# A change to a kernel

A Trainium2 kernel in Tile. Each change is traced through the code before it is run; then its result is given, and at the end why.

## The inputs

From the reference program:

~~~python
D_MODEL = 1024
BATCH = 1
SEQ = 256
DEPTH = 2
DEC_BATCH = 8
DEC_SEQ = 4
PAST_LEN = 2048
PAGE_SIZE = 128
HEAD_DIM = 64
A_WIDTH = D_MODEL // 2
N_HEADS = A_WIDTH // HEAD_DIM
DECAY_LORA = max(32, int(round(1.8 * D_MODEL ** 0.5 / 32)) * 32)
AAA_LORA = max(32, int(round(1.8 * D_MODEL ** 0.5 / 32)) * 32)
GATE_LORA = max(32, int(round(0.6 * D_MODEL ** 0.8 / 32)) * 32)
A_PROJ = 3 * A_WIDTH + DECAY_LORA + AAA_LORA + GATE_LORA
A_SPLITS = (A_WIDTH, 2 * A_WIDTH, 3 * A_WIDTH, 3 * A_WIDTH + DECAY_LORA, 3 * A_WIDTH + DECAY_LORA + AAA_LORA)
GN_EPS = 64e-5
POOL_WINDOWS = (2, 4, 8, 16)
N_POOL_GROUPS = len(POOL_WINDOWS)
B_WIDTH = D_MODEL // 2
POOL_GW = B_WIDTH // N_POOL_GROUPS
POOL_HIST = max(POOL_WINDOWS) - 1
P_TOTAL = A_PROJ + B_WIDTH
D_FF = 256 * ((8 * D_MODEL // 3 + 255) // 256)
N_SUB = 3
NORM_EPS = 1e-6
kernel_name = "rwkv7_pool_gated_hybrid_step"
_drawn_inputs = setup_inputs
def setup_inputs(seed: int = 0) -> dict:
    key = jax.random.key(seed)
    ks = iter(jax.random.split(key, 48))
    def nrm(shape, scale):
        return jax.random.normal(next(ks), shape, jnp.float32) * scale
    D = D_MODEL
    return {
        "x_prompt": nrm((BATCH, SEQ, D), 1.0),
        "x_sample": nrm((DEC_BATCH, DEC_SEQ, D), 1.0),
        "state_wkv": nrm((DEPTH, DEC_BATCH, N_HEADS, HEAD_DIM, HEAD_DIM), 0.3),
        "state_shift": nrm((DEPTH, DEC_BATCH, 1, A_PROJ), 1.0),
        "state_pool": nrm((DEPTH, DEC_BATCH, POOL_HIST, B_WIDTH), 1.0),
        "c_prompt": nrm((BATCH, D), 1.0),
        "c_sample": nrm((DEC_BATCH, D), 1.0),
        "norm_g": 1.0 + nrm((DEPTH, N_SUB, D), 0.05),
        "w_mod": nrm((DEPTH, D, 3 * N_SUB * D), 0.5 * D ** -0.5),
        "b_mod": nrm((DEPTH, 3 * N_SUB * D), 0.02),
        "w_ffn_in": nrm((DEPTH, 2, D, 2 * D_FF), D ** -0.5),
        "w_ffn_out": nrm((DEPTH, 2, D_FF, D), D_FF ** -0.5),
        "w_in": nrm((DEPTH, D, P_TOTAL), D ** -0.5),
        "mu_shift": jax.random.uniform(next(ks), (DEPTH, A_PROJ), jnp.float32),
        "w0": -1.0 + nrm((DEPTH, A_WIDTH), 1.0),
        "w2": nrm((DEPTH, DECAY_LORA, A_WIDTH), DECAY_LORA ** -0.5),
        "a0": nrm((DEPTH, A_WIDTH), 0.5),
        "a2": nrm((DEPTH, AAA_LORA, A_WIDTH), AAA_LORA ** -0.5),
        "g2": nrm((DEPTH, GATE_LORA, A_WIDTH), GATE_LORA ** -0.5),
        "k_k": 0.85 + nrm((DEPTH, A_WIDTH), 0.05),
        "k_a": 1.0 + nrm((DEPTH, A_WIDTH), 0.05),
        "r_k": nrm((DEPTH, N_HEADS, HEAD_DIM), 0.1),
        "ln_x_w": 1.0 + nrm((DEPTH, A_WIDTH), 0.05),
        "ln_x_b": nrm((DEPTH, A_WIDTH), 0.02),
        "w_pool": nrm((DEPTH, N_POOL_GROUPS, POOL_GW, POOL_GW), POOL_GW ** -0.5),
        "pool_scale": 1.0 + nrm((DEPTH, B_WIDTH), 0.1),
        "w_br_a": nrm((DEPTH, A_WIDTH, D), A_WIDTH ** -0.5),
        "w_br_b": nrm((DEPTH, B_WIDTH, D), B_WIDTH ** -0.5),
        "w_gate": nrm((DEPTH, D, 2 * D), D ** -0.5),
        "b_gate": nrm((DEPTH, 2 * D), 0.02),
        "w_out": nrm((DEPTH, D, D), D ** -0.5),
        "final_g": 1.0 + nrm((D,), 0.05),
    }
def setup_inputs(seed=0):
    import zlib
    import numpy as np
    out = dict(_drawn_inputs(seed))
    spreads = {}
    factors = {'ln_x_w': 8.0, 'ln_x_b': 21.539, 'b_gate': 8.0, 'pool_scale': 2.992}
    for name, (base, spread) in spreads.items():
        noise = np.random.default_rng([zlib.crc32(name.encode()), seed]).standard_normal(out[name].shape)
        drawn = base * np.exp(spread * noise) if base else spread * noise
        out[name] = __import__('jax').numpy.asarray(drawn.astype(out[name].dtype))
    for name, factor in factors.items():
        out[name] = (out[name] * factor).astype(out[name].dtype)
    return out
~~~

## The kernel

This version passes the check below. Parts that the changes do not touch are left out, as marked.

~~~python
import math
from contextlib import ExitStack
import numpy as np
import concourse.bass as bass
import concourse.tile as tile
from concourse import mybir
F32 = mybir.dt.float32
F32R = mybir.dt.float32r
AF = mybir.ActivationFunctionType
ALU = mybir.AluOpType
AX = mybir.AxisListType
PSUM = bass.MemoryType.PSUM
P = 128
D = 1024
KD = 8
TP = 256
NB = 8
TS = 4
NS = NB * TS
NT = TP + NS
DEPTH = 2
H = 8
HP = 4
CH = 64
NCH = TP // CH
DFF = 2816
KF = DFF // P
A_PROJ = 1824
NPA = 15
HIST = 15
WINDOWS = (2, 4, 8, 16)
PEXT = HIST + TP + NB * (HIST + TS)
SEXT = 1 + TP + NB * (TS + 1)
NC9 = 1 + NB
GN_EPS = 64e-5
NORM_EPS = 1e-6
C_DECAY = math.exp(-0.5)
IN_TILES = (
    [("la", 12)] + [("k", 4 + i) for i in range(4)] + [("r", i) for i in range(4)]
    + [("v", 8 + i) for i in range(4)] + [("gl", 13), ("gl", 14)]
    + [("pool", 15 + i) for i in range(4)]
)
SLOT = 16
STRIP = 8
def ffn_order(l, f):
    o = [("fi", l, f, m, k) for k in range(KD) for m in (0, KF, 1, KF + 1)]
    for j in range(2, KF):
        for m in (j, KF + j):
            o += [("fi", l, f, m, k) for k in range(KD)]
    o += [("fo", l, f, m, k) for m in range(KD) for k in range(KF)]
    return o
def mixer_order(l):
    o = [("in", l, 0, m, k) for k in range(KD) for m in range(4)]
    o += [("in", l, 0, m, k) for m in range(4, len(IN_TILES)) for k in range(KD)]
    for m in range(KD):
        o += [("ga", l, 0, KD + m, k) for k in range(KD)]
        o += [("bb", l, 0, m, k) for k in range(4)]
    o += [("ga", l, 0, m, k) for m in range(KD) for k in range(KD)]
    o += [("ba", l, 0, m, k) for m in range(KD) for k in range(4)]
    for h in range(2):
        o += [("wo", l, 0, m, k) for k in range(KD) for m in range(4 * h, 4 * h + 4)]
    return o
def weight_order():
    o = []
    for l in range(DEPTH):
        o += ffn_order(l, 0) + mixer_order(l) + ffn_order(l, 1)
    return o
PARAMS = [("norm_g", 24), ("b_mod", 72), ("mu", 15), ("w0", 4), ("a0", 4), ("k_k", 4), ("k_a", 4),
# ... lines 69 to 73 left out
NPAR = _o
CONSTS = [("ident", 128), ("bones", 128), ("cm", 128), ("ones", 128), ("hsel", 32), ("hb", 512),
# ... lines 76 to 81 left out
NCST = _o
def make_consts():
    c = np.zeros((P, NCST), np.float32)
    def put(name, a):
        o, w = COFF[name]
        c[: a.shape[0], o:o + w] = a.reshape(a.shape[0], w)
    p = np.arange(P)
    put("ident", np.eye(P, dtype=np.float32))
    same = (p[:, None] // 64 == p[None, :] // 64).astype(np.float32)
    put("bones", same)
    put("cm", np.eye(P, dtype=np.float32) - same / 64.0)
# ... lines 93 to 101 left out
    s, t = p % 64, np.arange(64)
    put("maskp", np.stack([s[:, None] < t, s[:, None] <= t], 1).astype(np.float32))
    s, t = p % 32, np.arange(32)
    blk = s[:, None] // TS == t // TS
    put("masks", np.stack([blk & (s[:, None] < t), blk & (s[:, None] <= t)], 1).astype(np.float32))
    put("bmask", ((p % 32)[:, None] // TS == np.arange(NB)).astype(np.float32))
    put("id32", ((p % 32)[:, None] == np.arange(32)).astype(np.float32))
    put("sel", ((p % 32)[:, None] == np.arange(NC9)).astype(np.float32))
    sc = np.ones(NT, np.float32)
    sc[0:TP:CH] = 0.0
# ... lines 112 to 115 left out
    put("eps", np.full((P, 1), NORM_EPS, np.float32))
    put("gneps", np.full((P, 1), GN_EPS, np.float32))
    return c
class Kernel:
    def __init__(self, ctx, tc, io):
        self.ctx, self.tc, self.nc, self.io = ctx, tc, tc.nc, io
        self.order = weight_order()
        self.wpos = 0
        self.nstrips = len(self.order) // STRIP
        self.raw, self.hl = {}, {}
        self.next_slot, self.next_split = 0, 0
        self.psn = 0
        self.fill = []
    def pool(self, name, bufs=1, **kw):
        return self.ctx.enter_context(self.tc.tile_pool(name=name, bufs=bufs, **kw))
    def load_slot(self):
        s = self.next_slot
        if s * SLOT >= len(self.order):
            return
        t = self.p_raw.tile([P, SLOT * P], F32, tag="raw", name=f"raw{s}")
        self.nc.sync.dma_start(out=t, in_=self.io["wflat"][s])
        self.raw[s] = t
        self.next_slot += 1
    def split_strip(self):
        j = self.next_split
        if j >= self.nstrips:
            return
        s, o = divmod(j * STRIP, SLOT)
        while self.next_slot <= s:
            self.load_slot()
        src = self.raw[s][:, o * P:(o + STRIP) * P]
        wh = self.p_hl.tile([P, STRIP * P], F32R, tag="wh", name=f"wh{j}")
        wl = self.p_hl.tile([P, STRIP * P], F32R, tag="wl", name=f"wl{j}")
        self.nc.scalar.copy(wh, src)
        self.nc.vector.tensor_tensor(out=wl, in0=src, in1=wh.bitcast(F32), op=ALU.subtract)
        self.hl[j] = (wh, wl)
        self.next_split += 1
        if o + STRIP == SLOT:
            del self.raw[s]
            self.load_slot()
    def weight(self, key):
        assert self.order[self.wpos] == key, (self.order[self.wpos], key)
        j, o = divmod(self.wpos, STRIP)
        while self.next_split <= min(j + self.AHEAD, self.nstrips - 1):
            self.split_strip()
        for x in [x for x in self.hl if x < j]:
            del self.hl[x]
        self.wpos += 1
        wh, wl = self.hl[j]
        return wh[:, o * P:(o + 1) * P], wl[:, o * P:(o + 1) * P]
    def mm3(self, ps, key, xh, xl, start, stop):
        wh, wl = self.weight(key)
        mm = self.nc.tensor.matmul
        mm(ps, wh, xh, start=start, stop=False)
        mm(ps, wh, xl, start=False, stop=False)
        mm(ps, wl, xh, start=False, stop=stop)
    def ps_mm(self):
        return self.p_mm.tile([P, 512], F32, tag="mm", name="psmm")
    def ps_wk(self):
        return self.p_wk.tile([P, 512], F32, tag="wk", name="pswk")
    def ps_any(self):
        self.psn += 1
        return self.ps_mm() if self.psn % 2 else self.ps_wk()
    def cst(self, name, rows=P):
        o, w = COFF[name]
        return self.consts[:rows, o:o + w]
    def par(self, l, name, i=None):
        o, w = POFF[name]
        if i is None:
            return self.params[l][:, o:o + w]
        return self.params[l][:, o + i:o + i + 1]
    def run_fill(self, n=1):
        for _ in range(n):
            while self.fill:
                try:
                    next(self.fill[0])
                    break
                except StopIteration:
                    self.fill.pop(0)
            else:
                return
    def drain_fill(self):
        while self.fill:
            self.run_fill()
    def load_mod(self, l, nb):
        t = []
        for h in range(2):
            m = self.p_raw.tile([P, 4, 512], F32, tag="raw", name=f"modw{l}_{nb}_{h}")
            self.nc.sync.dma_start(out=m, in_=self.io["wmod"][l, nb, h])
            t.append(m)
        return t
    def mod_rows(self, l, nb):
        nc = self.nc
        w = self.load_mod(l, nb)
        ps = self.ps_mm()
        for k in range(KD):
            q = k % 4
            nc.tensor.matmul(ps[32 * q:32 * q + 32, :], self.csilu[:, k, :], w[k // 4][:, k % 4, :],
                             start=(k < 4), stop=(k >= 4))
        rows = self.p_rows.tile([P, 512], F32, tag="rows", name="rows")
        nc.vector.tensor_copy(rows, ps)
        return rows
    def mod_cols(self, l, nb, rows):
        nc = self.nc
        ps = self.ps_mm()
        for j in range(4):
            nc.tensor.matmul(ps[:, 9 * j:9 * j + 9], rows[:, 128 * j:128 * j + 128], self.cst("sel"),
                             start=True, stop=True)
        o = POFF["b_mod"][0] + 4 * nb
        nc.vector.tensor_tensor(
            out=self.mod[l][:, 4 * nb:4 * nb + 4, :], in0=ps[:, 0:36].rearrange("p (j c) -> p j c", j=4),
            in1=self.params[l][:, o:o + 4].unsqueeze(2).to_broadcast([P, 4, NC9]), op=ALU.add)
        if nb % 2 == 0:
            return
        slot = nb // 2
        m = self.mod[l][:, 8 * slot:8 * slot + 8, :]
        if slot in (1, 4, 7):
            g = self.par(l, "norm_g")[:, 8 * (slot // 3):8 * (slot // 3) + 8]
            nc.vector.scalar_tensor_tensor(
                out=m, in0=m, scalar=1.0, in1=g.unsqueeze(2).to_broadcast([P, 8, NC9]),
                op0=ALU.add, op1=ALU.mult)
        elif slot in (2, 8):
            nc.vector.tensor_scalar(m, m, 0.5, None, op0=ALU.mult)
    def mod_stream(self, l, blocks):
        prev = None
        for nb in blocks:
            rows = self.mod_rows(l, nb)
            yield
            if prev is not None:
                self.mod_cols(l, *prev)
                yield
            prev = (nb, rows)
        self.mod_cols(l, *prev)
        yield
    def square(self, k):
        nc = self.nc
        x = self.x[:, k, :]
        if k == 0:
            self.ss = self.p_nrm.tile([P, NT], F32, tag="ss", name="ss")
            nc.gpsimd.tensor_tensor(out=self.ss, in0=x, in1=x, op=ALU.mult)
        elif k < KD - 1:
            t = self.p_nrm.tile([P, NT], F32, tag="sq", name="sq")
            nc.gpsimd.tensor_tensor(out=t, in0=x, in1=x, op=ALU.mult)
            nc.gpsimd.tensor_tensor(out=self.ss, in0=self.ss, in1=t, op=ALU.add)
        else:
            self.sq7 = self.p_nrm.tile([P, NT], F32, tag="sq7", name="sq7")
            nc.scalar.activation(out=self.sq7, in_=x, func=AF.Square)
    def rstd(self):
        nc = self.nc
        ps = self.ps_any()
        nc.tensor.matmul(ps[:, :NT], self.cst("ones"), self.ss, start=True, stop=False)
        nc.tensor.matmul(ps[:, :NT], self.cst("ones"), self.sq7, start=False, stop=True)
        r = self.p_nrm.tile([P, NT], F32, tag="rstd", name="rstd")
        nc.scalar.activation(out=r, in_=ps[:, :NT], func=AF.Sqrt, scale=1.0 / D, bias=self.cst("eps"))
        nc.vector.reciprocal(out=r, in_=r)
        return r
    def bc(self, m):
        return m[:, 1:NC9].unsqueeze(2).to_broadcast([P, NB, TS])
    def smp(self, ap):
        return ap.rearrange("p (b t) -> p b t", b=NB)
    def modnorm(self, l, sub):
        nc = self.nc
        r = self.rstd()
        uh = self.p_u.tile([P, KD, NT], F32R, tag="uh", name="uh")
        ul = self.p_u.tile([P, KD, NT], F32R, tag="ul", name="ul")
        for k in range(KD):
            sh = self.mod[l][:, 8 * (3 * sub) + k, :]
            g1 = self.mod[l][:, 8 * (3 * sub + 1) + k, :]
            t = self.p_nrm.tile([P, NT], F32, tag="xn", name="xn", bufs=2)
# ... lines 285 to 293 left out
    def split(self, src, hi, lo):
        self.nc.scalar.copy(hi, src)
        self.nc.vector.tensor_tensor(out=lo, in0=src, in1=hi.bitcast(F32), op=ALU.subtract)
    def residual(self, l, slot, m, ps):
        nc = self.nc
        x = self.x[:, m, :]
        g = self.mod[l][:, 8 * slot + m, :]
        nc.vector.scalar_tensor_tensor(out=x[:, :TP], in0=ps[:, :TP], scalar=g[:, 0:1], in1=x[:, :TP],
                                       op0=ALU.mult, op1=ALU.add)
        t = self.p_nrm.tile([P, NS], F32, tag="rs", name="rs", bufs=2)
        nc.vector.tensor_tensor(out=self.smp(t), in0=self.smp(ps[:, TP:NT]), in1=self.bc(g), op=ALU.mult)
        nc.vector.tensor_tensor(out=x[:, TP:], in0=x[:, TP:], in1=t, op=ALU.add)
        self.square(m)
    def ffn(self, l, f, nfill):
        nc = self.nc
        uh, ul = self.modnorm(l, 0 if f == 0 else 2)
        with self.tc.tile_pool(name=f"ffn{l}{f}", bufs=1) as ph:
            hh = ph.tile([P, KF, NT], F32R, tag="hh", name="hh")
            hl = ph.tile([P, KF, NT], F32R, tag="hlo", name="hl")
            def gated(j, pg, pu):
                s = ph.tile([P, NT], F32, tag="sg", name="sg", bufs=2)
                nc.scalar.activation(out=s, in_=pg[:, :NT], func=AF.Silu)
                h = ph.tile([P, NT], F32, tag="h", name="h", bufs=2)
                nc.vector.tensor_tensor(out=h, in0=s, in1=pu[:, :NT], op=ALU.mult)
                self.split(h, hh[:, j, :], hl[:, j, :])
            first = [self.ps_any() for _ in range(4)]
            for k in range(KD):
                for i, m in enumerate((0, KF, 1, KF + 1)):
                    self.mm3(first[i][:, :NT], ("fi", l, f, m, k), uh[:, k, :], ul[:, k, :], k == 0, k == KD - 1)
            gated(0, first[0], first[1])
# ... lines 324 to 332 left out
            for m in range(KD):
                ps = self.ps_any()
                for k in range(KF):
                    self.mm3(ps[:, :NT], ("fo", l, f, m, k), hh[:, k, :], hl[:, k, :], k == 0, k == KF - 1)
                self.residual(l, 2 if f == 0 else 8, m, ps)
            self.run_fill(nfill)
    def mixer(self, l):
        nc = self.nc
        tc = self.tc
        V, S, G, T = nc.vector, nc.scalar, nc.gpsimd, nc.tensor
        uh, ul = self.modnorm(l, 1)
        es = ExitStack()
        pl = es.enter_context(tc.tile_pool(name=f"mx{l}", bufs=1))
        def f4(name):
            return pl.tile([P, HP, NT], F32, tag=name, name=name)
        AR = pl.tile([P, HP, NCH, 2, CH], F32, tag="AR", name="AR")
        ARs = pl.tile([P, HP, 2, NS], F32, tag="ARs", name="ARs")
        BKs = pl.tile([P, HP, 2, NS], F32, tag="BKs", name="BKs")
        xk, xv, aa, bv, ex = f4("xk"), f4("xv"), f4("aa"), f4("bv"), f4("ex")
        sgl = pl.tile([P, 2, NT], F32, tag="sgl", name="sgl")
        gam = pl.tile([P, HP, NCH + NB], F32, tag="gam", name="gam")
        t2 = pl.tile([P, KD, NT], F32, tag="t2", name="t2")
        gA = pl.tile([P, KD, NT], F32, tag="gA", name="gA")
        shs = pl.tile([P, NPA, NB], F32, tag="shs", name="shs")
        sho = pl.tile([P, NPA, NC9], F32, tag="sho", name="sho")
        mu1 = pl.tile([P, NPA], F32, tag="mu1", name="mu1")
        ka1 = pl.tile([P, HP], F32, tag="ka1", name="ka1")
        nc.scalar.dma_start(out=shs, in_=self.io["shift"][l])
        V.tensor_scalar(mu1, self.par(l, "mu"), -1.0, 1.0, op0=ALU.mult, op1=ALU.add)
        V.tensor_scalar(ka1, self.par(l, "k_a"), -1.0, 1.0, op0=ALU.mult, op1=ALU.add)
        pe_cm = tc.tile_pool(name=f"mxe{l}", bufs=1)
        pe = pe_cm.__enter__()
        def e4(name):
            return pe.tile([P, HP, NT], F32, tag=name, name=name)
        xr, sig, cs, ep, en = e4("xr"), e4("sig"), e4("cs"), e4("ep"), e4("en")
        lora = pe.tile([P, 512], F32, tag="lora", name="lora")
        wpl = pe.tile([P, 4, P], F32, tag="wpl", name="wpl")
        nc.scalar.dma_start(out=lora, in_=self.io["lora"][l])
        nc.scalar.dma_start(out=wpl, in_=self.io["wpool"][l])
        xla = pe.tile([P, NT], F32, tag="xla", name="xla")
        th = pe.tile([64, NT], F32, tag="th", name="th")
        poolo = pe.tile([P, 4, NC9, HIST], F32, tag="poolo", name="poolo")
        def shifted(i, ps, dst):
            ext = pe.tile([P, SEXT], F32, tag="ext", name="ext", bufs=3)
# ... lines 377 to 389 left out
        def pooled(g, ps):
            w = WINDOWS[g]
            px = pe.tile([P, PEXT], F32, tag="px", name="px", bufs=2)
            pxs = px[:, HIST + TP:].rearrange("p (b t) -> p b t", b=NB)
            G.memset(px[:, 0:HIST], 0.0)
            nc.scalar.dma_start(out=poolo[:, g, 1:, :], in_=self.io["poolh"][l][:, g])
            G.tensor_copy(pxs[:, :, 0:HIST], poolo[:, g, 1:, :])
            S.copy(px[:, HIST:HIST + TP], ps[:, :TP])
            S.copy(pxs[:, :, HIST:], self.smp(ps[:, TP:NT]))
            cur, d = px, 1
            while d < w:
                nx = pe.tile([P, PEXT], F32, tag="pw", name="pw", bufs=2)
# ... lines 402 to 404 left out
            dd = pe.tile([P, NT], F32, tag="dd", name="dd", bufs=2)
# ... lines 406 to 416 left out
        def pool_out(g, dd):
            ps = self.ps_mm()
            T.matmul(ps[:, :NT], wpl[:, g, :], dd, start=True, stop=True)
            yb = pe.tile([P, NT], F32, tag="yb", name="yb", bufs=2)
            S.activation(out=yb, in_=ps[:, :NT], func=AF.Copy, scale=self.par(l, "pool_scale", g))
            self.split(yb, ybh[:, g, :], ybl[:, g, :])
        def lora_mm(which):
            for j in range(4):
                ps = self.ps_wk()
                rows = slice(0, 64) if which == "w" else slice(64, 128)
                rhs = th if which == "w" else xla[64:128, :]
                T.matmul(ps[:, :NT], lora[rows, 128 * j:128 * j + 128], rhs, start=True, stop=True)
                dst, b = (sig, "w0") if which == "w" else (aa, "a0")
                S.activation(out=dst[:, j, :], in_=ps[:, :NT], func=AF.Sigmoid, bias=self.par(l, b, j))
        dds = {}
        def project(m, ps):
            name, i = IN_TILES[m]
            if name == "la":
                shifted(i, ps, xla)
                S.activation(out=th, in_=xla[0:64, :], func=AF.Tanh)
            elif name in "krv":
                shifted(i, ps, {"k": xk, "r": xr, "v": xv}[name][:, i % 4, :])
            elif name == "gl":
                shifted(i, ps, sgl[:, i - 13, :])
                S.activation(out=sgl[:, i - 13, :], in_=sgl[:, i - 13, :], func=AF.Sigmoid)
            else:
                dds[i - 15] = pooled(i - 15, ps)
        def strip_in(m):
            ps = self.ps_mm()
            for k in range(KD):
                self.mm3(ps[:, :NT], ("in", l, 0, m, k), uh[:, k, :], ul[:, k, :], k == 0, k == KD - 1)
            project(m, ps)
        def st_decay():
            for j in range(HP):
                V.tensor_tensor_scan(out=cs[:, j, :], data0=self.cst("scan"), data1=sig[:, j, :], initial=0.0,
                                     op0=ALU.mult, op1=ALU.add)
            S.activation(out=en, in_=cs, func=AF.Exp, scale=C_DECAY)
            S.activation(out=ep, in_=cs, func=AF.Exp, scale=-C_DECAY)
            V.tensor_tensor(out=ex, in0=cs, in1=sig, op=ALU.subtract)
            S.activation(out=ex, in_=ex, func=AF.Exp, scale=-C_DECAY)
            V.tensor_copy(gam[:, :, 0:NCH], ep[:, :, CH - 1:TP:CH])
            V.tensor_copy(gam[:, :, NCH:], ep[:, :, TP + TS - 1:NT:TS])
        kk = cs
        def st_kk():
# ... lines 461 to 467 left out
            rn = pe.tile([8, NT], F32, tag="rn", name="rn")
# ... lines 469 to 475 left out
        def st_k():
            for j in range(HP):
                S.activation(out=sig[:, j, :], in_=aa[:, j, :], func=AF.Identity,
                             scale=self.par(l, "k_a", j), bias=ka1[:, j:j + 1])
            V.tensor_tensor(out=xk, in0=xk, in1=sig, op=ALU.mult)
        def st_ab():
            V.tensor_tensor(out=aa, in0=aa, in1=kk, op=ALU.mult)
            V.scalar_tensor_tensor(out=ex, in0=kk, scalar=-1.0, in1=ex, op0=ALU.mult, op1=ALU.mult)
            for j in range(HP):
                G.tensor_copy(AR[:, j, :, 0, :], ex[:, j, :TP].rearrange("p (c t) -> p c t", c=NCH))
            G.tensor_copy(ARs[:, :, 0, :], ex[:, :, TP:])
            V.tensor_tensor(out=aa, in0=aa, in1=en, op=ALU.mult)
        def st_bonus():
            for j in range(HP):
                V.scalar_tensor_tensor(out=sig[:, j, :], in0=xr[:, j, :], scalar=self.par(l, "r_k", j),
                                       in1=xk[:, j, :], op0=ALU.mult, op1=ALU.mult)
                ps = self.ps_wk()
                T.matmul(ps[:, :NT], self.cst("bones"), sig[:, j, :], start=True, stop=True)
                V.tensor_tensor(out=bv[:, j, :], in0=xv[:, j, :], in1=ps[:, :NT], op=ALU.mult)
        def st_rk():
            V.tensor_tensor(out=xk, in0=xk, in1=en, op=ALU.mult)
            for j in range(HP):
                V.tensor_tensor(out=AR[:, j, :, 1, :], in0=xr[:, j, :TP].rearrange("p (c t) -> p c t", c=NCH),
                                in1=ep[:, j, :TP].rearrange("p (c t) -> p c t", c=NCH), op=ALU.mult)
            V.tensor_tensor(out=ARs[:, :, 1, :], in0=xr[:, :, TP:], in1=ep[:, :, TP:], op=ALU.mult)
            G.tensor_copy(BKs[:, :, 0, :], aa[:, :, TP:])
            G.tensor_copy(BKs[:, :, 1, :], xk[:, :, TP:])
# ... lines 503 to 526 left out
        ybh = pe.tile([P, 4, NT], F32R, tag="en", name="ybh")
        ybl = pe.tile([P, 4, NT], F32R, tag="ep", name="ybl")
# ... lines 529 to 532 left out
        def gate_b():
            for m in range(KD):
# ... lines 535 to 539 left out
                gb = pe.tile([P, NT], F32, tag="gb", name="gb", bufs=2)
# ... lines 541 to 550 left out
        def gate_a():
            for m in range(KD):
                ps = self.ps_mm()
                for k in range(KD):
                    self.mm3(ps[:, :NT], ("ga", l, 0, m, k), uh[:, k, :], ul[:, k, :], k == 0, k == KD - 1)
                    if k == 3:
                        yield
                S.activation(out=gA[:, m, :], in_=ps[:, :NT], func=AF.Sigmoid, bias=self.par(l, "b_gate", m))
                yield
        for _ in gate_b():
# ... lines 561 to 564 left out
        pw_cm = tc.tile_pool(name=f"mxw{l}", bufs=1)
        pw = pw_cm.__enter__()
        tm = {n: pw.tile([P, 2, 512], F32, tag=f"tm{n}", name=f"tm{n}") for n in "ABKV"}
        MB = pw.tile([P, 2, 2, HP, 2, CH], F32, tag="MB", name="MB")
        MK = pw.tile([P, 2, 2, HP, 2, CH], F32, tag="MK", name="MK")
        UV = pw.tile([P, HP, 64], F32, tag="UV", name="UV")
        BKT = pw.tile([P, HP, 64], F32, tag="BKT", name="BKT")
        BKhs = pw.tile([P, HP, 2, NS], F32, tag="BKhs", name="BKhs")
        SCs = pw.tile([P, HP, 2, NS], F32, tag="SCs", name="SCs")
        AS = pw.tile([P, HP, 64], F32, tag="AS", name="AS")
        Xs = pw.tile([P, HP, 64], F32, tag="Xs", name="Xs")
        Gs = pw.tile([P, HP, NS], F32, tag="Gs", name="Gs")
        Mc = pw.tile([P, 16, 32], F32, tag="Mc", name="Mc")
        Gc = pw.tile([P, 16, 32], F32, tag="Gc", name="Gc")
        Tc = pw.tile([P, 16, 32], F32, tag="Tc", name="Tc")
# ... lines 580 to 594 left out
        ps = self.ps_wk()
# ... lines 596 to 609 left out
        def substitute():
            for s in range(31):
                n = 31 - s
                sh = pw.tile([P, 16, 32], F32, tag="sh", name="sh", bufs=2)
                V.stream_shuffle(sh[:, :, :n], Mc[:, :, s + 1:], [s] * 32)
                V.tensor_tensor(out=sh[:, :, :n], in0=sh[:, :, :n],
                                in1=Gc[:, :, s:s + 1].to_broadcast([P, 16, n]), op=ALU.mult)
                V.tensor_tensor(out=Gc[:, :, s + 1:], in0=Gc[:, :, s + 1:], in1=sh[:, :, :n], op=ALU.add)
                yield
        def substitute_s():
            g5 = Gs.rearrange("p h (b t) -> p h b t", b=NB)
            for s in range(TS - 1):
                sh = pw.tile([P, 16, 32], F32, tag="sh", name="sh", bufs=2)[:, :HP, :]
                V.stream_shuffle(sh, SCs[:, :, 0, :], [TS * (p // TS) + s for p in range(32)])
                s5 = sh.rearrange("p h (b t) -> p h b t", b=NB)
                n = TS - 1 - s
                V.tensor_tensor(out=s5[:, :, :, s + 1:], in0=s5[:, :, :, s + 1:],
                                in1=g5[:, :, :, s:s + 1].to_broadcast([P, HP, NB, n]), op=ALU.mult)
                V.tensor_tensor(out=g5[:, :, :, s + 1:], in0=g5[:, :, :, s + 1:], in1=s5[:, :, :, s + 1:], op=ALU.add)
        sub = substitute()
        def steps(n):
            for _ in range(n):
                next(sub, None)
# ... lines 633 to 658 left out
        AT, BT, KT, VT = (tm[n] for n in "ABKV")
        ps = self.ps_wk()
# ... lines 661 to 666 left out
        ps = self.ps_wk()
# ... lines 668 to 678 left out
        for hp in range(HP):
            s0 = pw.tile([P, NB, 64], F32, tag="s0", name="s0", bufs=2)
# ... lines 681 to 686 left out
            ms = pw.tile([P, NB, 64], F32, tag="ms", name="ms", bufs=2)
# ... lines 688 to 691 left out
        ps = self.ps_wk()
# ... lines 693 to 701 left out
        self.run_fill()
        ps = self.ps_wk()
        for hp in range(HP):
            for e in range(2):
# ... lines 706 to 712 left out
        Ysb = pl.tile([P, HP, NT], F32, tag="xk", name="Y")
        ps = self.ps_wk()
        for hp in range(HP):
            for e in range(2):
                r = slice(64 * e, 64 * e + 64)
                T.matmul(ps[r, 32 * hp:32 * hp + 32], UV[r, hp, :], SCs[r, hp, 1, :], start=True, stop=False)
                r2 = slice(64 * e + 32, 64 * e + 64)
                T.matmul(ps[r, 32 * hp:32 * hp + 32], AS[r2, hp, :], self.cst("ident")[r2, r2], start=False, stop=True)
        S.copy(Ysb[:, :, TP:], ps[:, 0:128].rearrange("p (h t) -> p h t", h=HP))
        for hp in range(HP):
            s0 = pw.tile([P, NB, 64], F32, tag="s0", name="s0", bufs=2)
            nc.scalar.dma_start(out=s0, in_=self.io["wkv"][l][:, hp])
            uv = pw.tile([P, NB, 64], F32, tag="ms", name="ms", bufs=2)
            G.tensor_tensor(out=uv, in0=UV[:, hp, :].unsqueeze(1).to_broadcast([P, NB, 64]), in1=bm, op=ALU.mult)
            G.tensor_tensor(out=s0, in0=s0, in1=gam[:, hp, NCH:].unsqueeze(2).to_broadcast([P, NB, 64]), op=ALU.mult)
            ps = self.ps_wk()
            for e in range(2):
                r = slice(64 * e, 64 * e + 64)
                T.matmul(ps[r, :], BKT[r, hp, :], uv[r].rearrange("p b v -> p (b v)"), start=True, stop=True)
            V.tensor_tensor(out=s0, in0=s0, in1=ps.rearrange("p (b v) -> p b v", b=NB), op=ALU.add)
            nc.sync.dma_start(out=self.io["o_wkvs"][l][:, hp], in_=s0)
            steps(2)
            self.run_fill()
        for i in range(2):
            ps = self.ps_wk()
            for h in range(H):
                hp, e = divmod(h, 2)
# ... lines 740 to 750 left out
        O1 = pw.tile([P, 16, 32], F32, tag="sh", name="O1", bufs=2)
        ps = self.ps_wk()
        for i in range(2):
            for e in range(2):
# ... lines 755 to 765 left out
        for q in range(2):
            r, r2 = slice(64 * q, 64 * q + 32), slice(64 * q + 32, 64 * q + 64)
            G.tensor_copy(G64[r, :, :, :, 0, 0:32].rearrange("p i e h t -> p (i e h) t"), Gc[r])
            G.tensor_copy(G64[r2, :, :, :, 0, 32:64].rearrange("p i e h t -> p (i e h) t"), Gc[r2])
        ps = self.ps_wk()
        for u in range(16):
            for q in range(2):
# ... lines 773 to 779 left out
        WT = pl.tile([P, 2, HP, 2, CH], F32, tag="aa", name="WT")
        for q in range(2):
            ps = self.ps_wk()
            r = slice(64 * q, 64 * q + 64)
            for hp in range(HP):
# ... lines 785 to 790 left out
        UT = pl.tile([P, 2, 512], F32, tag="ex", name="UT")
        Sbd = {c: pw.tile([P, HP, 128], F32, tag=("Mc", "Tc", "Gc")[c - 1], name=f"S{c}") for c in range(1, NCH)}
        Sfin = pw.tile([P, HP, 64], F32, tag="Sf", name="Sf")
        for c in range(1, NCH):
            G.memset(Sbd[c], 0.0)
        for c in range(NCH):
            i, q = divmod(c, 2)
            r = slice(64 * q, 64 * q + 64)
            if q == 0:
                ups = self.ps_wk()
                for h in range(H):
                    hp, e = divmod(h, 2)
                    for qq in range(2):
                        rr = slice(64 * qq, 64 * qq + 64)
                        T.matmul(ups[rr, 64 * h:64 * h + 64], G64[rr, i, e, hp, 0, :], X1[rr, i, e, hp, 0, :],
                                 start=(h == 0), stop=(c + qq == 0 and h == H - 1))
            pps = self.ps_wk()
            for h in range(H):
                hp, e = divmod(h, 2)
                T.matmul(pps[64 * e:64 * e + 64, 64 * hp:64 * hp + 64], KT[r, i, 64 * h:64 * h + 64],
                         VT[r, i, 64 * h:64 * h + 64], start=(hp == 0), stop=False)
            if c:
                for hp in range(HP):
                    T.matmul(ups[r, 128 * hp:128 * hp + 128], WT[:, q, hp, i, :], Sbd[c][:, hp, :],
                             start=False, stop=(hp == HP - 1))
                sg = pw.tile([P, HP, 64], F32, tag="Sg", name="Sg")
                for e in range(2):
# ... lines 818 to 823 left out
            for h in range(H):
                hp, e = divmod(h, 2)
                T.matmul(pps[64 * e:64 * e + 64, 64 * hp:64 * hp + 64], BT[r, i, 64 * h:64 * h + 64],
                         UT[r, i, 64 * h:64 * h + 64], start=False, stop=(hp == HP - 1))
            p3 = pps[:, 0:256].rearrange("p (h v) -> p h v", h=HP)
            for e in range(2):
                re = slice(64 * e, 64 * e + 64)
                dst = Sbd[c + 1][re, :, 64 * e:64 * e + 64] if c + 1 < NCH else Sfin[re]
                if c:
                    V.tensor_tensor(out=dst, in0=sg[re], in1=p3[re], op=ALU.add)
                else:
                    V.tensor_copy(dst, p3[re])
            self.run_fill()
        nc.sync.dma_start(out=self.io["o_wkvp"][l], in_=Sfin)
        Yv = Ysb[:, :, :TP].rearrange("p h (i q t) -> p h i q t", i=2, q=2)
        for q in range(2):
            ps = self.ps_wk()
            r = slice(64 * q, 64 * q + 64)
            n = 0
            for i in range(2):
                c = 2 * i + q
                for hp in range(HP):
                    o = 128 * hp + 64 * i
                    for e in range(2):
                        h = 2 * hp + e
                        d = ps[64 * e:64 * e + 64, o:o + 64]
                        T.matmul(d, VT[r, i, 64 * h:64 * h + 64], MK[r, i, e, hp, 1, :],
                                 start=(n == 0), stop=False)
                        T.matmul(d, UT[r, i, 64 * h:64 * h + 64], MB[r, i, e, hp, 1, :],
                                 start=False, stop=(i == 1 and hp == HP - 1 and c == 0))
                    n += 1
            for i in range(2):
                c = 2 * i + q
                if c:
                    for hp in range(HP):
                        o = 128 * hp + 64 * i
                        T.matmul(ps[:, o:o + 64], Sbd[c][:, hp, :], AR[:, hp, c, 1, :],
                                 start=False, stop=(i == 1 and hp == HP - 1))
            S.copy(Yv[:, :, :, q, :], ps.rearrange("p (h i t) -> p h i t", h=HP, i=2))
            self.run_fill()
        pw_cm.__exit__(None, None, None)
        pt_cm = tc.tile_pool(name=f"mxt{l}", bufs=1)
        pt = pt_cm.__enter__()
        g2a = pt.tile([P, 512], F32, tag="g2a", name="g2a")
        g2b = pt.tile([32, 512], F32, tag="g2b", name="g2b")
        nc.scalar.dma_start(out=g2a, in_=self.io["g2a"][l])
        nc.scalar.dma_start(out=g2b, in_=self.io["g2b"][l])
        yw = pt.tile([P, HP, NT], F32, tag="yw", name="yw")
        sq = pt.tile([P, HP, NT], F32, tag="ysq", name="ysq")
        for j in range(HP):
            ps = self.ps_wk()
            T.matmul(ps[:, :NT], self.cst("cm"), Ysb[:, j, :], start=True, stop=True)
            S.activation(out=sq[:, j, :], in_=ps[:, :NT], func=AF.Square)
            V.tensor_scalar(yw[:, j, :], ps[:, :NT], self.par(l, "ln_w", j), None, op0=ALU.mult)
        self.run_fill()
        ps = self.ps_wk()
        for j in range(HP):
            T.matmul(ps[:8, :NT], self.cst("hsel")[:, 8 * j:8 * j + 8], sq[:, j, :], start=(j == 0), stop=(j == HP - 1))
        rn = pt.tile([8, NT], F32, tag="yrn", name="yrn")
# ... lines 883 to 887 left out
        yah = pt.tile([P, HP, NT], F32R, tag="yah", name="yah")
        yal = pt.tile([P, HP, NT], F32R, tag="yal", name="yal")
        for j in range(HP):
            ps = self.ps_wk()
            T.matmul(ps[:, :NT], self.cst("hb", 8)[:, 128 * j:128 * j + 128], rn, start=True, stop=True)
            pg = self.ps_wk()
            T.matmul(pg[:, :NT], g2a[:, 128 * j:128 * j + 128], sgl[:, 0, :], start=True, stop=False)
            T.matmul(pg[:, :NT], g2b[:, 128 * j:128 * j + 128], sgl[0:32, 1, :], start=False, stop=True)
            V.tensor_tensor(out=yw[:, j, :], in0=yw[:, j, :], in1=ps[:, :NT], op=ALU.mult)
            V.scalar_tensor_tensor(out=yw[:, j, :], in0=yw[:, j, :], scalar=self.par(l, "ln_b", j), in1=bv[:, j, :],
                                   op0=ALU.add, op1=ALU.add)
            V.tensor_tensor(out=yw[:, j, :], in0=yw[:, j, :], in1=pg[:, :NT], op=ALU.mult)
            self.split(yw[:, j, :], yah[:, j, :], yal[:, j, :])
        mh = self.p_u.tile([P, KD, NT], F32R, tag="uh", name="mh")
        ml = self.p_u.tile([P, KD, NT], F32R, tag="ul", name="ml")
        for m in range(KD):
            ps = self.ps_mm()
            for k in range(4):
                self.mm3(ps[:, :NT], ("ba", l, 0, m, k), yah[:, k, :], yal[:, k, :], k == 0, k == 3)
            V.tensor_tensor(out=gA[:, m, :], in0=gA[:, m, :], in1=ps[:, :NT], op=ALU.mult)
            V.tensor_tensor(out=gA[:, m, :], in0=gA[:, m, :], in1=t2[:, m, :], op=ALU.add)
            self.split(gA[:, m, :], mh[:, m, :], ml[:, m, :])
        for hf in range(2):
            pss = [self.ps_mm() if hf == 0 else self.ps_wk() for _ in range(4)]
            for k in range(KD):
                for i in range(4):
                    self.mm3(pss[i][:, :NT], ("wo", l, 0, 4 * hf + i, k), mh[:, k, :], ml[:, k, :], k == 0, k == KD - 1)
            for i in range(4):
                self.residual(l, 5, 4 * hf + i, pss[i])
        pt_cm.__exit__(None, None, None)
        es.close()
    def run(self):
        nc, io = self.nc, self.io
        self.AHEAD = 1
        p_c = self.pool("const")
        self.p_raw = self.pool("raw", bufs=3)
        self.p_hl = self.pool("hl", bufs=2)
        self.p_rows = self.pool("rows", bufs=2)
        self.p_nrm = self.pool("nrm", bufs=1)
        self.p_u = self.pool("u", bufs=1)
        self.p_mm = self.pool("psmm", bufs=4, space=PSUM)
        self.p_wk = self.pool("pswk", bufs=4, space=PSUM)
        self.consts = p_c.tile([P, NCST], F32, name="consts")
        nc.scalar.dma_start(out=self.consts, in_=io["consts"])
        cc = p_c.tile([P, KD, NC9], F32, name="cc")
        nc.scalar.dma_start(out=cc, in_=io["c"])
        self.x = p_c.tile([P, KD, NT], F32, name="x")
        nc.scalar.dma_start(out=self.x, in_=io["x"])
        self.params, self.mod = [], []
        for l in range(DEPTH):
            t = p_c.tile([P, NPAR], F32, name=f"par{l}")
            nc.scalar.dma_start(out=t, in_=io["params"][l])
            self.params.append(t)
            self.mod.append(p_c.tile([P, 72, NC9], F32, name=f"mod{l}"))
        fg = p_c.tile([P, KD], F32, name="fg")
        nc.scalar.dma_start(out=fg, in_=io["final_g"])
        self.csilu = p_c.tile([P, KD, 32], F32, name="csilu")
        nc.vector.memset(self.csilu, 0.0)
        nc.scalar.activation(out=self.csilu[:, :, :NC9], in_=cc, func=AF.Silu)
        for k in range(KD):
            self.square(k)
        for _ in self.mod_stream(0, range(0, 4)):
            pass
        for _ in self.mod_stream(0, range(4, 18)):
            pass
        for l in range(DEPTH):
            if l + 1 < DEPTH:
                self.fill = [self.mod_stream(l + 1, range(0, 18))]
            self.ffn(l, 0, 6)
            self.mixer(l)
            self.drain_fill()
            self.ffn(l, 1, 6)
        r = self.rstd()
        yo = self.p_u.tile([P, KD, NT], F32, tag="uh", name="yo")
        for k in range(KD):
            nc.vector.tensor_tensor(out=yo[:, k, :], in0=self.x[:, k, :], in1=r, op=ALU.mult)
            nc.vector.tensor_scalar(yo[:, k, :], yo[:, k, :], fg[:, k:k + 1], None, op0=ALU.mult)
            if k % 4 == 3:
                nc.sync.dma_start(out=io["o_y"][:, k - 3:k + 1], in_=yo[:, k - 3:k + 1, :])
        assert self.wpos == len(self.order)
def colmajor(a, n):
    b = np.zeros(n * P, np.float32)
    b[: a.size] = a.ravel()
    return b.reshape(n, P).T
def pack(inp):
    d = {k: np.asarray(v) for k, v in inp.items()}
    f = np.float32
    o = {}
    x = np.concatenate([d["x_prompt"].reshape(TP, D), d["x_sample"].reshape(NS, D)], 0)
    o["x"] = x.T.reshape(KD, P, NT).transpose(1, 0, 2)
    c = np.concatenate([d["c_prompt"], d["c_sample"]], 0)
    o["c"] = c.T.reshape(KD, P, NC9).transpose(1, 0, 2)
    o["consts"] = make_consts()
    win = np.zeros((DEPTH, D, 19 * P), f)
    win[:, :, :A_PROJ] = d["w_in"][:, :, :A_PROJ]
    win[:, :, NPA * P:] = d["w_in"][:, :, A_PROJ:]
    src = {"fi": lambda l, f_: d["w_ffn_in"][l, f_], "fo": lambda l, f_: d["w_ffn_out"][l, f_],
           "in": lambda l, f_: win[l], "ga": lambda l, f_: d["w_gate"][l],
           "ba": lambda l, f_: d["w_br_a"][l], "bb": lambda l, f_: d["w_br_b"][l],
           "wo": lambda l, f_: d["w_out"][l]}
    order = weight_order()
    wf = np.empty((len(order) // SLOT, P, SLOT, P), f)
    for n, (name, l, f_, m, k) in enumerate(order):
        if name == "in":
            m = IN_TILES[m][1]
        wf[n // SLOT, :, n % SLOT] = src[name](l, f_)[k * P:(k + 1) * P, m * P:(m + 1) * P]
    o["wflat"] = wf.reshape(len(order) // SLOT, P, SLOT * P)
    wm = d["w_mod"].reshape(DEPTH, 2, 4, P, 18, 512)
    o["wmod"] = wm.transpose(0, 4, 1, 3, 2, 5)
    par = np.zeros((DEPTH, P, NPAR), f)
    names = {"norm_g": "norm_g", "b_mod": "b_mod", "mu": "mu_shift", "w0": "w0", "a0": "a0", "k_k": "k_k", "k_a": "k_a",
             "r_k": "r_k", "ln_w": "ln_x_w", "ln_b": "ln_x_b", "pool_scale": "pool_scale", "b_gate": "b_gate"}
    for l in range(DEPTH):
        for n, (off, w) in POFF.items():
            par[l, :, off:off + w] = colmajor(d[names[n]][l], w)
    o["params"] = par
    o["final_g"] = colmajor(d["final_g"], KD)
    o["lora"] = np.concatenate([d["w2"], d["a2"]], 1)
    o["g2a"] = d["g2"][:, :P]
    o["g2b"] = d["g2"][:, P:]
    o["wpool"] = d["w_pool"].transpose(0, 2, 1, 3)
    sh = np.zeros((DEPTH, NB, NPA * P), f)
    sh[:, :, :A_PROJ] = d["state_shift"][:, :, 0]
    o["shift"] = sh.reshape(DEPTH, NB, NPA, P).transpose(0, 3, 2, 1)
    ph = d["state_pool"].reshape(DEPTH, NB, HIST, 4, P)
    o["poolh"] = ph.transpose(0, 4, 3, 1, 2)
    st = d["state_wkv"].reshape(DEPTH, NB, HP, 2, 64, 64)
    o["wkv"] = st.transpose(0, 3, 5, 2, 1, 4).reshape(DEPTH, P, HP, NB, 64)
    return {k: np.ascontiguousarray(v) for k, v in o.items()}
OUTS = {"o_y": (P, KD, NT), "o_wkvp": (DEPTH, P, HP, 64), "o_wkvs": (DEPTH, P, HP, NB, 64),
        "o_shift": (DEPTH, P, NPA, NC9), "o_pool": (DEPTH, P, 4, NC9, HIST)}
def unpack(r):
    y = r["o_y"].transpose(1, 0, 2).reshape(D, NT).T
    yp = np.ascontiguousarray(y[:TP]).reshape(1, TP, D)
    ys = np.ascontiguousarray(y[TP:]).reshape(NB, TS, D)
    wp = r["o_wkvp"].reshape(DEPTH, 2, 64, HP, 64).transpose(0, 3, 1, 4, 2).reshape(DEPTH, 1, H, 64, 64)
    ws = r["o_wkvs"].reshape(DEPTH, 2, 64, HP, NB, 64).transpose(0, 4, 3, 1, 5, 2).reshape(DEPTH, NB, H, 64, 64)
    sh = r["o_shift"].transpose(0, 3, 2, 1).reshape(DEPTH, NC9, NPA * P)[:, :, :A_PROJ]
    po = r["o_pool"].transpose(0, 3, 4, 2, 1).reshape(DEPTH, NC9, HIST, 4 * P)
    return (yp, ys, np.ascontiguousarray(wp), np.ascontiguousarray(sh[:, 0:1])[:, :, None, :],
            np.ascontiguousarray(po[:, 0:1]), np.ascontiguousarray(ws),
            np.ascontiguousarray(sh[:, 1:])[:, :, None, :], np.ascontiguousarray(po[:, 1:]))
def kernel(**inputs):
    import concourse.bacc as bacc
    from concourse.bass_utils import run_bass_kernel_spmd
    arrays = pack(inputs)
    nc = bacc.Bacc("TRN2", target_bir_lowering=False, num_devices=1)
    io = {}
    for name, a in arrays.items():
        io[name] = nc.dram_tensor(f"in_{name}", a.shape, F32, kind="ExternalInput").ap()
    for name, shape in OUTS.items():
        io[name] = nc.dram_tensor(name, shape, F32, kind="ExternalOutput").ap()
    with tile.TileContext(nc) as tc, ExitStack() as ctx:
        with tc.manual_schedule():
            Kernel(ctx, tc, io).run()
    r = run_bass_kernel_spmd(nc, [{f"in_{k}": v for k, v in arrays.items()}], core_ids=[0])
    return unpack(r.results[0])
~~~

## The check

Each version is built for the chip and then run in the instruction-level simulator with its race detector on. The run must end, and the outputs must be finite and agree with the reference within bounds. A version can fail by a data race, a semaphore race, a deadlock, NaN or inf, wrong values, a read of memory that it has not written, or a refusal by the build. The simulator fills memory that was never written with NaN and refuses most reads of bytes that still belong to an earlier tile. Tile gives a tile its slot at its first write; tiles of one tag take their slots in the order in which the code first writes them, while other ready work may be reordered; a deadlock over slots is found when the kernel is built.

## Change 1, to the kernel above

~~~diff
--- before.py
+++ after.py
@@ -40,8 +40,8 @@
     + [("v", 8 + i) for i in range(4)] + [("gl", 13), ("gl", 14)]
     + [("pool", 15 + i) for i in range(4)]
 )
-SLOT = 16
-STRIP = 8
+SLOT = 8
+STRIP = 4
 def ffn_order(l, f):
     o = [("fi", l, f, m, k) for k in range(KD) for m in (0, KF, 1, KF + 1)]
     for j in range(2, KF):
@@ -125,6 +125,7 @@
         self.raw, self.hl = {}, {}
         self.next_slot, self.next_split = 0, 0
         self.psn = 0
+        self.last = None
         self.fill = []
     def pool(self, name, bufs=1, **kw):
         return self.ctx.enter_context(self.tc.tile_pool(name=name, bufs=bufs, **kw))
@@ -165,10 +166,12 @@
         return wh[:, o * P:(o + 1) * P], wl[:, o * P:(o + 1) * P]
     def mm3(self, ps, key, xh, xl, start, stop):
         wh, wl = self.weight(key)
-        mm = self.nc.tensor.matmul
-        mm(ps, wh, xh, start=start, stop=False)
-        mm(ps, wh, xl, start=False, stop=False)
-        mm(ps, wl, xh, start=False, stop=stop)
+        for n, (w, x) in enumerate(((wh, xh), (wh, xl), (wl, xh))):
+            if self.last is None:
+                self.last = self.nc.tensor.matmul(ps, w, x, start=start, stop=False)
+                continue
+            with self.tc.issue_after(self.last.ins):
+                self.last = self.nc.tensor.matmul(ps, w, x, start=start and n == 0, stop=stop and n == 2)
     def ps_mm(self):
         return self.p_mm.tile([P, 512], F32, tag="mm", name="psmm")
     def ps_wk(self):
@@ -199,25 +202,25 @@
             self.run_fill()
     def load_mod(self, l, nb):
         t = []
-        for h in range(2):
-            m = self.p_raw.tile([P, 4, 512], F32, tag="raw", name=f"modw{l}_{nb}_{h}")
-            self.nc.sync.dma_start(out=m, in_=self.io["wmod"][l, nb, h])
+        for h in range(4):
+            m = self.p_mw.tile([P, 2, 512], F32, tag="modw", name=f"modw{l}_{nb}_{h}")
+            self.nc.sync.dma_start(out=m, in_=self.io["wmod"][l, nb, :, 2 * h:2 * h + 2])
             t.append(m)
         return t
     def mod_rows(self, l, nb):
         nc = self.nc
         w = self.load_mod(l, nb)
-        ps = self.ps_mm()
+        ps = self.p_md.tile([P, 512], F32, tag="md", name="psmd")
         for k in range(KD):
             q = k % 4
-            nc.tensor.matmul(ps[32 * q:32 * q + 32, :], self.csilu[:, k, :], w[k // 4][:, k % 4, :],
+            nc.tensor.matmul(ps[32 * q:32 * q + 32, :], self.csilu[:, k, :], w[k // 2][:, k % 2, :],
                              start=(k < 4), stop=(k >= 4))
         rows = self.p_rows.tile([P, 512], F32, tag="rows", name="rows")
         nc.vector.tensor_copy(rows, ps)
         return rows
     def mod_cols(self, l, nb, rows):
         nc = self.nc
-        ps = self.ps_mm()
+        ps = self.p_md.tile([P, 512], F32, tag="md", name="psmd")
         for j in range(4):
             nc.tensor.matmul(ps[:, 9 * j:9 * j + 9], rows[:, 128 * j:128 * j + 128], self.cst("sel"),
                              start=True, stop=True)
@@ -237,16 +240,11 @@
         elif slot in (2, 8):
             nc.vector.tensor_scalar(m, m, 0.5, None, op0=ALU.mult)
     def mod_stream(self, l, blocks):
-        prev = None
         for nb in blocks:
             rows = self.mod_rows(l, nb)
             yield
-            if prev is not None:
-                self.mod_cols(l, *prev)
-                yield
-            prev = (nb, rows)
-        self.mod_cols(l, *prev)
-        yield
+            self.mod_cols(l, nb, rows)
+            yield
     def square(self, k):
         nc = self.nc
         x = self.x[:, k, :]
@@ -908,7 +906,7 @@
             V.tensor_tensor(out=gA[:, m, :], in0=gA[:, m, :], in1=t2[:, m, :], op=ALU.add)
             self.split(gA[:, m, :], mh[:, m, :], ml[:, m, :])
         for hf in range(2):
-            pss = [self.ps_mm() if hf == 0 else self.ps_wk() for _ in range(4)]
+            pss = [self.ps_mm() if hf == 0 or i == 0 else self.ps_wk() for i in range(4)]
             for k in range(KD):
                 for i in range(4):
                     self.mm3(pss[i][:, :NT], ("wo", l, 0, 4 * hf + i, k), mh[:, k, :], ml[:, k, :], k == 0, k == KD - 1)
@@ -918,15 +916,17 @@
         es.close()
     def run(self):
         nc, io = self.nc, self.io
-        self.AHEAD = 1
+        self.AHEAD = 0
         p_c = self.pool("const")
-        self.p_raw = self.pool("raw", bufs=3)
-        self.p_hl = self.pool("hl", bufs=2)
-        self.p_rows = self.pool("rows", bufs=2)
+        self.p_raw = self.pool("raw", bufs=4)
+        self.p_mw = self.pool("modw", bufs=2)
+        self.p_hl = self.pool("hl", bufs=4)
+        self.p_rows = self.pool("rows", bufs=1)
         self.p_nrm = self.pool("nrm", bufs=1)
         self.p_u = self.pool("u", bufs=1)
         self.p_mm = self.pool("psmm", bufs=4, space=PSUM)
-        self.p_wk = self.pool("pswk", bufs=4, space=PSUM)
+        self.p_wk = self.pool("pswk", bufs=3, space=PSUM)
+        self.p_md = self.pool("psmd", bufs=1, space=PSUM)
         self.consts = p_c.tile([P, NCST], F32, name="consts")
         nc.scalar.dma_start(out=self.consts, in_=io["consts"])
         cc = p_c.tile([P, KD, NC9], F32, name="cc")
@@ -992,8 +992,8 @@
             m = IN_TILES[m][1]
         wf[n // SLOT, :, n % SLOT] = src[name](l, f_)[k * P:(k + 1) * P, m * P:(m + 1) * P]
     o["wflat"] = wf.reshape(len(order) // SLOT, P, SLOT * P)
-    wm = d["w_mod"].reshape(DEPTH, 2, 4, P, 18, 512)
-    o["wmod"] = wm.transpose(0, 4, 1, 3, 2, 5)
+    wm = d["w_mod"].reshape(DEPTH, KD, P, 18, 512)
+    o["wmod"] = wm.transpose(0, 3, 2, 1, 4)
     par = np.zeros((DEPTH, P, NPAR), f)
     names = {"norm_g": "norm_g", "b_mod": "b_mod", "mu": "mu_shift", "w0": "w0", "a0": "a0", "k_k": "k_k", "k_a": "k_a",
              "r_k": "r_k", "ln_w": "ln_x_w", "ln_b": "ln_x_b", "pool_scale": "pool_scale", "b_gate": "b_gate"}
@@ -1038,7 +1038,6 @@
     for name, shape in OUTS.items():
         io[name] = nc.dram_tensor(name, shape, F32, kind="ExternalOutput").ap()
     with tile.TileContext(nc) as tc, ExitStack() as ctx:
-        with tc.manual_schedule():
-            Kernel(ctx, tc, io).run()
+        Kernel(ctx, tc, io).run()
     r = run_bass_kernel_spmd(nc, [{f"in_{k}": v for k, v in arrays.items()}], core_ids=[0])
     return unpack(r.results[0])
~~~

### Trace

1. The hunks in order.
   - SLOT 16→8 and STRIP 8→4: shapes of `raw`, `wh`, `wl`, `wflat`.
   - `self.last` is new. `mm3` chains its three matmuls with `tc.issue_after(self.last.ins)`.
   - `load_mod`: four tiles [P,2,512] in a new tag `modw`, with a new `wmod` index.
   - `mod_rows` and `mod_cols`: PSUM comes from the new tag `md`, and `w[k // 2][:, k % 2, :]` is read.
   - `mod_stream`: columns follow their own rows, with no delay of one block.
   - `wo`: the second half takes one `mm` bank and three `wk` banks.
   - `run`: AHEAD 0; `raw` 4, `modw` 2, `hl` 4, `rows` 1, `wk` 3, `md` 1.
   - `pack`: `wmod` layout. `kernel`: `manual_schedule` is removed.

2. Do the weight counts divide? One ffn is 2·22·8 + 8·22 = 352 + 176 = 528. The mixer is 19·8 + 8·(8+4) + 64 + 32 + 64 = 152 + 96 + 160 = 408. A layer is 1464 and two are 2928. 2928/8 = 366 slots and 2928/4 = 732 strips, both whole. The last strip is 731: `divmod(2924, 8)` = (365, 4), slot 365 exists, and its trailing `load_slot` returns because 366·8 ≥ 2928.

3. Trips of `weight` with AHEAD 0. At wpos 0, j = 0, `next_split <= 0` is true, strip 0 is split from slot 0, columns 0:512. At wpos 4, j = 1, strip 1 takes columns 512:1024; then `o + STRIP == SLOT` (4+4), `raw[0]` is dropped and slot 1 is loaded. At wpos 1464, j = 366, slot 183, o = 0. At wpos 2927, j = 731, o = 3, columns 384:512 of a 512-wide tile. `pack` fills `wf[n // SLOT, :, n % SLOT]` with the same constant, so key and bytes agree.

4. Space. Before: raw 3·8192, hl 2·2·4096, rows 2·2048 = 24576 + 16384 + 4096 = 45056 bytes per partition. After: raw 4·4096, modw 2·4096, hl 2·4·2048, rows 2048 = 16384 + 8192 + 16384 + 2048 = 43008. It shrinks. PSUM is 4 + 3 + 1 = 8 tiles of one 2 KiB bank, and the Trainium skill's page on PSUM gives eight banks per partition, so all eight are taken and none is over.

5. `mm3` flags. On the very first call, n = 0 goes through the `None` branch with `start=start, stop=False`, then `continue`; n = 1 gets False/False, n = 2 gets False/stop. Later calls: n = 0 start, n = 2 stop. The operands are (wh,xh), (wh,xl), (wl,xh), as before. Each edge points from an earlier-traced PE instruction to the next one, so the edges alone form a line and cannot close a circle. The edge carries no semaphore; operand readiness still comes from tile tracking of `wh`, `wl`, `uh`, `ul`.

6. `wmod` values. `reshape(DEPTH, KD, P, 18, 512)` puts row k·128+p at [k,p]; transpose (0,3,2,1,4) gives (l, nb, p, k, n). `[l, nb, :, 2h:2h+2]` is (128, 2, 512), matching the tile. k = 0 reads w[0][:,0], k = 3 reads w[1][:,1], k = 7 reads w[3][:,1]: rows k each time. `csilu[:, k, :]` pairs with the same k. Values are unchanged.

7. Four `modw` tiles on two slots: can the load of h = 2 wait for ever? In code order its DMA precedes the matmuls that free h = 0. With `manual_schedule` gone, ready work may pass a stalled load. DMA 0 and DMA 1 land; matmuls k = 0, 1 need only w[0], `csilu` and the `md` slot; they finish and h = 0 is released; DMA 2 takes that slot. k = 2, 3 free h = 1 for DMA 3, and k = 4..7 follow. The next block's first load waits for k = 4, 5. The workable order DMA0, DMA1, k0–3, DMA2, DMA3, k4–7 keeps every tag in its code order. The removal of the manual order is what lets this close, if `manual_schedule` would have held k = 0, 1 behind the stalled load.

8. `md` with one slot and `rows` with one. Block nb: psmd is written, copied into `rows`, and released by the copy. `mod_cols` then writes psmd again, reads `rows`, and the vector add releases it. Block nb+1's matmuls need the slot freed by that add; its `rows` copy needs the four column matmuls done. With the old delayed stream, rows of nb+1 would have been written before columns of nb read the old ones, and one slot would have jammed. The new `mod_stream` puts columns first, so the chain is linear.

9. Yield count: before, 1 + 17·2 + 1 = 36; after, 18·2 = 36. `run_fill` therefore moves to whatever follows in `self.fill` at the same call, and the `weight` assert on key order keeps its meaning. Within a block pair, `nb` even writes `mod` columns 4nb.. before the odd one applies the gain over 8 entries; both go through the same tile and are tracked.

10. `wk` at three. In the printed chunk loop, `ups` lives across q = 0, 1 and `pps` per chunk: two live. In the `yah` loop, `ps` and `pg`: two. In `wo` hf = 1: i = 0 is `mm`, i = 1..3 are `wk`: three, exactly the count. ffn `first` takes two from each tag through `ps_any`. Between first writes of the three `wo` tiles only `mm3` calls occur, and nothing waits for a fourth. The left-out mixer lines that take `ps_wk` are not guessed at.

11. Can free scheduling break accumulation? `pps` sets `start=(hp == 0)` and leaves the other column groups to find cleared bits; the Trainium skill's PSUM page says `first_mm` clears the whole bank over the written quadrants, so a later column group issued earlier would lose its sum. All these matmuls target one PSUM tile in one bank, and Tile orders same-bank accesses per bank: two TensorE instructions keep queue order. The skill also states that matmuls start and complete in program order. So the first start stays first. `mod_rows` uses four separate quadrants, each k<4 start preceding its k+4 over the same bytes.

12. Reused tags under reordering: `Ysb` on `xk`, `WT` on `aa`, `UT` on `ex`, `Sbd` on `Mc`, `Tc`, `Gc`, `ybh` on `en`. Each new tile gets its slot only after all accessors of the old one, and first writes follow code order. Early issue in one tag takes a slot only after every earlier tile of that tag has one, so an earlier instruction is not robbed. With steps 7 and 8, a valid order exists for the printed lines.

13. A PE-side circle between the chain and the fills? Fill matmuls of `mod_rows` carry no chain edge and use `md`, which no `mm3` touches. `gate_a` half-open across a `yield` holds one of four `mm` banks; fills no longer compete for that tag. Nothing printed closes a loop.

14. Weighing. No wrong index, flag, size or slot count was found. The riskiest new access is the third `modw` load on two slots, closed by k = 0, 1 reading only `w[0]`. Remaining doubt lies in slot pressure in unseen `wk` users and in the freed schedule, where a deadlock would be the likeliest failure. The forecast is a pass.

Verdict before the run: it passes the check (chance of passing: 75 in 100).

### Result

The version passed the check.

## Why change 1 passed

A near version deadlocked:

~~~text
DeadlockException: Deadlock detected!
Tile ext_3493 (needed by I-3494, InstMemset from kernel.py::381) is waiting for a slot of tag 'ext' (without tag= or offset=, a tile's tag is its name) of pool 'mxe0' (bufs=3); all of that tag's slots are held by ext_3462, ext_3473, ext_3483.
Tile px_4243 (needed by I-4244, InstMemset from kernel.py::397) is waiting for a slot of tag 'px' (without tag= or offset=, a tile's tag is its name) of pool 'mxe0' (bufs=2); all of that tag's slots are held by px_4135, px_4185.
[cut]
~~~

From that version to this one:

~~~diff
--- before.py
+++ after.py
@@ -241,14 +241,9 @@
             nc.vector.tensor_scalar(m, m, 0.5, None, op0=ALU.mult)
     def mod_stream(self, l, blocks):
-        prev = None
         for nb in blocks:
             rows = self.mod_rows(l, nb)
             yield
-            if prev is not None:
-                self.mod_cols(l, *prev)
-                yield
-            prev = (nb, rows)
-        self.mod_cols(l, *prev)
-        yield
+            self.mod_cols(l, nb, rows)
+            yield
     def square(self, k):
         nc = self.nc
~~~

The easiest place to break is the modulation stream: `self.p_rows = self.pool("rows", bufs=1)` and `self.p_md` with one slot.

The line that keeps it right is `self.mod_cols(l, nb, rows)` directly after `mod_rows`. Block nb's copy frees `md`, its column matmuls free `rows`, and its vector add frees `md` again before block nb+1 needs either.

The near version differs only there: it ran `mod_rows` of nb+1 before `mod_cols(l, *prev)`. The copy of nb+1 then waits for `rows`, held for the columns of nb. Those columns need the `md` slot held by nb+1's row sums, which only that copy releases. The rule, stated under the check above, is that tiles of one tag are first written, and so take slots, in code order, so the scheduler cannot put the columns first. By the code, the circle closes already at blocks 0 and 1 of `range(0, 4)`.

The printed message names `ext` and `px`, not `rows` or `md`, and the rest is cut. Likely those are downstream: their memsets need no data, take slots early, then wait for readers that depend on the unfinished modulation. The build found the deadlock, so no program of the near version existed.

On a chip. No chip run of this version is shown, and a pass in the simulator leaves that open.

The trace in hindsight. Step 8 decided it and foresaw the near version: "one slot would have jammed". It names the chain but leaves implicit that the single `md` slot is what stops the columns from being moved ahead; with the order of `md` tiles fixed, both single slots make the circle.

The counts hold on recount: 2928 weights, 366 slots, 732 strips, 45056 to 43008 bytes, eight PSUM banks, 36 yields.

Step 7's closing words, "The removal of the manual order is what lets this close", rest on a guess about `manual_schedule`; the printed code does not show it, and that variant is not run. Step 10 left the unseen `ps_wk` users open, and step 14 the freed schedule; the build and simulator pass settle both for this version.

To carry over. When a change cuts a staging tag and a PSUM tag to one slot each, walk the producer and consumer in code order: where both write tiles of that PSUM tag, a consumer delayed past the next producer closes a circle that reordering cannot undo. A deadlock message may list other tags' waiting tiles, so compare the differing lines too.
